# A change to a kernel

A Trainium2 kernel in raw Bass. Each change is traced through the code before it is run; then its result is given, and at the end why.

## The inputs

From the reference program:

~~~python
D_MODEL = 1024
BATCH = 1
SEQ = 128
DEPTH = 1
DEC_BATCH = 1
DEC_SEQ = 1024
PAST_LEN = 128
GRID_W = 64
CONV_WIDTH = D_MODEL // 2
MLSTM_HEADS = 4
MLSTM_DH = (D_MODEL // 2) // MLSTM_HEADS
MLSTM_W = MLSTM_HEADS * MLSTM_DH
MLSTM_CHUNK = 64
N_DIRS = 2
IN_COLS = 3 * CONV_WIDTH + 4 * MLSTM_W + 2 * N_DIRS * MLSTM_HEADS
PEER_HEADS = 8
PEER_DQ = 256
PEER_NKEYS = 128
PEER_N = PEER_NKEYS * PEER_NKEYS
PEER_TOPK = 16
PEER_BLOCK = 128
EPS = 1e-6
kernel_name = 'hymba_shortconv_bimlstm_peer_dit_step'
_drawn_inputs = setup_inputs
def setup_inputs(seed: int = 0) -> dict:
    key = jax.random.key(seed)
    ks = jax.random.split(key, 24)
    nrm = jax.random.normal
    D = D_MODEL
    f = jnp.float32
    return {
        'x_prompt': nrm(ks[0], (BATCH, SEQ, D), f),
        'x_sample': nrm(ks[1], (DEC_BATCH, DEC_SEQ, D), f),
        'state_C': 0.5 * nrm(ks[2], (DEC_BATCH, DEPTH, N_DIRS, MLSTM_HEADS, MLSTM_DH, MLSTM_DH), f),
        'state_n': 0.5 * nrm(ks[3], (DEC_BATCH, DEPTH, N_DIRS, MLSTM_HEADS, MLSTM_DH), f),
        'state_m': nrm(ks[4], (DEC_BATCH, DEPTH, N_DIRS, MLSTM_HEADS), f),
        'c': nrm(ks[5], (DEC_BATCH, D), f),
        'c_ctx': nrm(ks[6], (D,), f),
        'w_ada': 0.5 * D ** -0.5 * nrm(ks[7], (DEPTH, D, 6 * D), f),
        'b_ada': 0.01 * nrm(ks[8], (DEPTH, 6 * D), f),
        'g_norm1': 1.0 + 0.01 * nrm(ks[9], (DEPTH, D), f),
        'w_in': D ** -0.5 * nrm(ks[10], (DEPTH, D, IN_COLS), f),
        'b_igate': 0.1 * nrm(ks[11], (DEPTH, N_DIRS, MLSTM_HEADS), f),
        'b_fgate': 3.0 + 0.1 * nrm(ks[12], (DEPTH, N_DIRS, MLSTM_HEADS), f),
        'conv_w': 3.0 ** -0.5 * nrm(ks[13], (DEPTH, 3, CONV_WIDTH), f),
        'conv_b': 0.01 * nrm(ks[14], (DEPTH, CONV_WIDTH), f),
        'g_mlstm': 1.0 + 0.01 * nrm(ks[15], (DEPTH, MLSTM_HEADS, MLSTM_DH), f),
        'w_out': D ** -0.5 * nrm(ks[16], (DEPTH, D, D), f),
        'g_norm2': 1.0 + 0.01 * nrm(ks[17], (DEPTH, D), f),
        'peer_wq': D ** -0.5 * nrm(ks[18], (DEPTH, D, PEER_HEADS * PEER_DQ), f),
        'peer_k1': (PEER_DQ // 2) ** -0.5 * nrm(ks[19], (DEPTH, PEER_NKEYS, PEER_DQ // 2), f),
        'peer_k2': (PEER_DQ // 2) ** -0.5 * nrm(ks[20], (DEPTH, PEER_NKEYS, PEER_DQ // 2), f),
        'peer_u': D ** -0.5 * nrm(ks[21], (DEPTH, PEER_N, D), f),
        'peer_v': 0.3 * nrm(ks[22], (DEPTH, PEER_N, D), f),
        'g_final': 1.0 + 0.01 * nrm(ks[23], (D,), f),
    }
def setup_inputs(seed=0):
    import zlib
    import numpy as np
    out = dict(_drawn_inputs(seed))
    spreads = {}
    factors = {'state_C': 33.956,
     'state_n': 51.495,
     'state_m': 22.08,
     'g_norm1': 2.841,
     'conv_b': 44.738,
     'g_mlstm': 64.0,
     'g_norm2': 60.64,
     'g_final': 32.042}
    for name, (base, spread) in spreads.items():
        noise = np.random.default_rng([zlib.crc32(name.encode()), seed]).standard_normal(out[name].shape)
        drawn = base * np.exp(spread * noise) if base else spread * noise
        out[name] = __import__('jax').numpy.asarray(drawn.astype(out[name].dtype))
    for name, factor in factors.items():
        out[name] = (out[name] * factor).astype(out[name].dtype)
    return out
~~~

## The kernel

This version passes the check below. Parts that the changes do not touch are left out, as marked.

~~~python
from contextlib import ExitStack
import concourse.bass as bass
from concourse import mybir
ALU = mybir.AluOpType
ACT = mybir.ActivationFunctionType
F32 = mybir.dt.float32
U32 = mybir.dt.uint32
X = mybir.AxisListType.X
P = 128
D = 1024
KC = D // P
NT = 9
TOK = NT * P
BANK = 512
HEADS = 4
DH = 128
GRID = 64
PH = 8
TOPK = 16
KEYS = 128
EPS = 1e-6
LOW = -1.0e30
DROPPED = -3.0e38
KINDS = 7
CG, XG, BG, Q, K, V, OG = range(KINDS)
SPANS = [(0, 512), (512, 1024), (1024, TOK)]
def carry_wait(nc, t, engine):
    spot = t["carry"]
    if engine == "act":
        nc.scalar.copy(spot[:, 0:1], t["ident"][:, 0:1])
    elif engine == "pool":
        return nc.gpsimd.tensor_tensor(spot[:, 1:2], t["ident"][:, 0:1], t["ident"][:, 0:1], ALU.add)
    else:
        nc.vector.memset(spot[:, 2:3], 0.0)
def modulation_stage(nc, ctx, t, ident, hT, started):
    PIECES, SLOTS = 12, 4
    FIRST = 2 * D // BANK
    FULL, MODS = 2, 3
    ROWS = 3 * 32 + 2
    HALF = KC // 2
    with ExitStack() as own:
        def sb(name, shape):
            return own.enter_context(nc.sbuf_tensor(name, shape, F32))
        def psum(name, shape):
            return own.enter_context(nc.psum_tensor(name, shape, F32))
        def sem(name):
            return ctx.enter_context(nc.semaphore(name))
        wada = sb("wada", [P, SLOTS, KC, BANK])
        cond, silu = sb("cond", [P, KC, 2]), sb("silu", [P, KC, 2])
        mod = sb("mod", [P, PIECES, P])
        xt, square, st = sb("xt", [P, NT, D]), sb("square", [P, D]), sb("st", [P, NT, 4])
        g1, gain, shift = sb("g1", [P, KC]), sb("gain", [P, KC, 2]), sb("shift", [P, KC, 2])
        diag = sb("rstd_diag", [P, FULL, P])
        ps_mod, ps_col = [psum(f"ps_mod{j}", [P, BANK]) for j in range(MODS)], psum("ps_col", [P, FIRST, P])
        ps = [psum(f"psn{j}", [P, KC, P]) for j in range(FULL)]
        cond_in, bias_in, g1_in = sem("cond_in"), sem("bias_in"), sem("g1_in")
        piece_in = [sem(f"piece_in{j}") for j in range(SLOTS)]
        x_in = [sem(f"x_in{i}") for i in range(NT)]
        mod_zeroed, ps_zeroed, silu_done = sem("mod_zeroed"), sem("ps_zeroed"), sem("silu_done")
        piece_used, biased, columns_done = sem("piece_used"), sem("biased"), sem("columns_done")
        gain_ready, meansq, rooted, scaled = sem("gain_ready"), sem("meansq"), sem("rooted"), sem("scaled")
        turned, low_evicted, high_evicted = sem("turned"), sem("low_evicted"), sem("high_evicted")
        mod_out = sem("mod_out")
        def condition(i):
            return min(i, 1)
        def place(i, k):
            return hT[:, k, i * P:(i + 1) * P]
        with nc.Block() as block:
            @block.sync
            def _(sp):
                sp.dma_start(cond[:], t["cond"]).then_inc(cond_in, 16)
                def load_piece(j):
                    if j >= SLOTS:
                        sp.wait_ge(piece_used, j - SLOTS + 1)
                    sp.dma_start(wada[:, j % SLOTS], t["w_ada"][j]).then_inc(piece_in[j % SLOTS], 16)
                def load_x(i):
                    sp.dma_start(xt[:, i], t["x"][i]).then_inc(x_in[i], 16)
                load_piece(0)
                load_piece(1)
                sp.dma_start(g1[:], t["g_norm1"]).then_inc(g1_in, 16)
                load_x(0)
                sp.wait_ge(mod_zeroed, 1)
                b_rows = t["b_ada"].rearrange("(j q n) -> q j n", q=4, n=P)
                for q in range(4):
                    sp.dma_start(mod[32 * q:32 * q + 2], b_rows[q].partition_broadcast(2)).then_inc(bias_in, 16)
                load_piece(2)
                load_x(1)
                load_piece(3)
                for i in range(2, NT):
                    load_x(i)
                for j in range(FIRST, PIECES):
                    load_piece(j)
                sp.wait_ge(biased, PIECES)
                mod_rows = t["mod"].rearrange("c (j q n) -> q c j n", q=4, n=P)
                for q in range(4):
                    sp.dma_start(mod_rows[q], mod[32 * q:32 * q + 2]).then_inc(mod_out, 16)
                sp.wait_ge(mod_out, 64)
            @block.gpsimd
            def _(pool):
                nc.gpsimd.memset(mod[:], 0.0).then_inc(mod_zeroed, 1)
                nc.gpsimd.memset(ident[:], 1.0)
                pool.drain()
                nc.gpsimd.affine_select(out=ident[:], in_=ident[:], compare_op=ALU.is_equal, fill=0.0,
                                        base=0, pattern=[[-1, P]], channel_multiplier=1).then_inc(started, 1)
            @block.scalar
            def _(act):
                act.wait_ge(cond_in, 16)
                nc.scalar.activation(silu[:], cond[:], ACT.Silu).then_inc(silu_done, 1)
                def root(i):
                    act.wait_ge(meansq, i + 1)
                    nc.scalar.activation(st[:, i, 2:3], st[:, i, 1:2], ACT.Sqrt).then_inc(rooted, 1)
                def evict_low(i):
                    act.wait_ge(turned, i + 1)
                    c = condition(i)
                    for k in range(HALF):
                        last = nc.scalar.activation(place(i, k), ps[i % FULL][:, k], ACT.Identity,
                                                    bias=shift[:, k, c:c + 1], scale=gain[:, k, c:c + 1])
                    last.then_inc(low_evicted, 1)
                for i in range(FULL):
                    root(i)
                act.wait_ge(gain_ready, 1)
                for i in range(NT):
                    evict_low(i)
                    if i + FULL < NT:
                        root(i + FULL)
            @block.tensor
            def _(pe):
                def multiply(j):
                    pe.wait_ge(piece_in[j % SLOTS], 16 * (j // SLOTS) + 16)
                    if j >= MODS:
                        pe.wait_ge(biased, j - MODS + 1)
                    for k in range(KC):
                        for q in range(4):
                            last = nc.tensor.matmul(ps_mod[j % MODS][32 * q:32 * q + 2, 0:P], silu[:, k, :],
                                                    wada[:, j % SLOTS, k, q * P:(q + 1) * P],
                                                    start=(k == 0), stop=(k == KC - 1))
                    last.then_inc(piece_used, 1)
                def turn(i):
                    pe.wait_ge(scaled, i + 1)
                    if i >= FULL:
                        pe.wait_ge(low_evicted, i - FULL + 1)
                        pe.wait_ge(high_evicted, i - FULL + 1)
                    for k in range(KC):
                        last = nc.tensor.matmul(ps[i % FULL][:, k], xt[:, i, k * P:(k + 1) * P], diag[:, i % FULL],
                                                start=True, stop=True)
                    last.then_inc(turned, 1)
                pe.wait_ge(ps_zeroed, MODS)
                pe.wait_ge(silu_done, 1)
                multiply(0)
                multiply(1)
                turn(0)
                multiply(2)
                turn(1)
                multiply(3)
                for j in range(FIRST):
                    pe.wait_ge(biased, j + 1)
                    last = nc.tensor.transpose(ps_col[:, j, 0:ROWS], mod[0:ROWS, j, :], ident[0:ROWS, 0:ROWS])
                last.then_inc(columns_done, 1)
                for i in range(FULL, NT):
                    turn(i)
                    multiply(i + FIRST - FULL)
                for j in range(NT + FIRST - FULL, PIECES):
                    multiply(j)
            @block.vector
            def _(dve):
                def bias(j):
                    dve.wait_ge(piece_used, j + 1)
                    nc.vector.tensor_tensor(mod[0:ROWS, j, :], ps_mod[j % MODS][0:ROWS, 0:P], mod[0:ROWS, j, :],
                                            ALU.add).then_inc(biased, 1)
                def scale(i):
                    dve.wait_ge(x_in[i], 16)
                    nc.vector.tensor_tensor_reduce(out=square[:], in0=xt[:, i], in1=xt[:, i], scale=1.0,
                                                   scalar=0.0, op0=ALU.mult, op1=ALU.add, accum_out=st[:, i, 0:1])
                    dve.drain()
                    nc.vector.tensor_scalar(st[:, i, 1:2], st[:, i, 0:1], 1.0 / D, EPS, ALU.mult,
                                            ALU.add).then_inc(meansq, 1)
                    dve.wait_ge(rooted, i + 1)
                    nc.vector.reciprocal(st[:, i, 3:4], st[:, i, 2:3])
                    dve.drain()
                    if i >= FULL:
                        dve.wait_ge(turned, i - FULL + 1)
                    nc.vector.tensor_scalar(diag[:, i % FULL], ident[:], st[:, i, 3:4], None,
                                            ALU.mult).then_inc(scaled, 1)
                def evict_high(i):
                    dve.wait_ge(turned, i + 1)
                    c = condition(i)
                    for k in range(HALF, KC):
                        last = nc.vector.tensor_scalar(place(i, k), ps[i % FULL][:, k], gain[:, k, c:c + 1],
                                                       shift[:, k, c:c + 1], ALU.mult, ALU.add)
                    last.then_inc(high_evicted, 1)
                for j in range(MODS):
                    nc.vector.memset(ps_mod[j][:, 0:P], 0.0).then_inc(ps_zeroed, 1)
                dve.wait_ge(started, 1)
                dve.wait_ge(bias_in, 64)
                bias(0)
                bias(1)
                scale(0)
                bias(2)
                scale(1)
                bias(3)
                dve.wait_ge(g1_in, 16)
                dve.wait_ge(columns_done, 1)
                for j in range(2):
                    ks = slice(4 * j, 4 * j + 4)
                    column = ps_col[:, j, :].rearrange("p (q r) -> p q r", r=32)[:, :, 0:2]
                    nc.vector.tensor_copy(shift[:, ks], column)
                for j in range(2):
                    ks = slice(4 * j, 4 * j + 4)
                    column = ps_col[:, 2 + j, :].rearrange("p (q r) -> p q r", r=32)[:, :, 0:2]
                    nc.vector.scalar_tensor_tensor(out=gain[:, ks], in0=column, scalar=1.0,
                                                   in1=g1[:, ks].unsqueeze(2).to_broadcast([P, 4, 2]),
                                                   op0=ALU.add, op1=ALU.mult)
                dve.drain()
                nc.vector.memset(t["carry"][:, 2:3], 0.0).then_inc(gain_ready, 1)
                for i in range(NT):
                    evict_high(i)
                    if i + FULL < NT:
                        scale(i + FULL)
                        bias(i + FIRST)
                for j in range(NT + FIRST - FULL, PIECES):
                    bias(j)
def mod_vector(t, cond, v):
    return t["mod"][cond, v * D:(v + 1) * D].partition_broadcast(P)
PROLOGUE = HANDED_ON = ("q", "v", "k")
BODY = ["ktok", "og", "vtok", "s", "u0", "a0", "cg", "kv0", "xg", "num0", "u1", "a1", "k", "kv1", "bg",
        "num1", "q", "v", "hT"]
NJ = len(BODY)
PROJ = {"cg": CG, "xg": XG, "bg": BG, "q": Q, "k": K, "v": V, "og": OG}
def region_of(name):
    return BODY.index(name) % 2
def left_out(h, name, region=None):
    if not isinstance(h, int) or h < HEADS - 1:
        return 0
    return sum(BODY.index(x) < BODY.index(name) and region in (None, region_of(x)) for x in HANDED_ON)
def job_done(h, name):
    return h * NJ + (len(PROLOGUE) + BODY.index(name) + 1 - left_out(h, name))
def region_free(h, name):
    r, j = region_of(name), BODY.index(name)
    before = sum(region_of(x) == r for x in PROLOGUE) + sum(region_of(x) == r for x in BODY[:j])
    return r, h * sum(region_of(x) == r for x in BODY) + (1 + before - left_out(h, name, r))
def region_free_first(name):
    return region_of(name), 1 + sum(region_of(x) == region_of(name) for x in PROLOGUE[:PROLOGUE.index(name)])
def evicted(h, name):
    r, value = region_free(h, name)
    return r, value + 1
def mixer_stage(nc, ctx, t, ident, hT, wo, gfin, wo_in, started):
    W = DH + 1
    with ExitStack() as own:
        def sb(name, shape):
            return own.enter_context(nc.sbuf_tensor(name, shape, F32))
        def sem(name):
            return ctx.enter_context(nc.semaphore(name))
        w = sb("w", [P, KINDS, KC, P])
        qT, kT, vT, og = (sb(n, [P, TOK]) for n in ("qT", "kT", "vT", "ogT"))
        ktok = sb("ktok", [P, NT, P])
# ... lines 256 to 266 left out
        den = sb("den", [P, 2, NT])
        rows = sb("rows", [HEADS, 2, TOK])
        ones = sb("ones", [HEADS, P])
        new = sb("new", [P, 2, W])
        mixed = sb("mixed_rows", [P, 2, TOK])
        conv = sb("conv", [P, 4, 4])
        gm = sb("gm", [P, HEADS])
        neg_u, decay = sb("neg_u", [HEADS, 2, TOK]), sb("decay", [HEADS, 2, TOK])
        cols, masks = sb("cols", [P, 2, 2, NT, HEADS]), sb("masks", [P, 2, P])
        wg, gb, m0 = sb("wg", [P, KC, P]), sb("gb", [P, 1]), sb("m0", [HEADS, 2])
        keep, low, top = (sb(n, [HEADS, TOK]) for n in ("keep", "low", "top"))
        ends, newm = sb("ends", [HEADS, 3, NT]), sb("newm", [HEADS, 2])
        def lent(tensor):
            return tensor[0:HEADS].rearrange("h c n -> h (c n)")
        gi, gf = [u[0:HEADS, :], y[0:HEADS, :]], [lent(qa), lent(kw)]
        lg, bsum = [lent(hsum), lent(sT)], lent(seen)
        gmb, em = rows, mixed[0:HEADS]
        chunks = lambda a: a.rearrange("h (c n) -> h c n", c=NT)
        ps_cols = own.enter_context(nc.psum_tensor("psgc", [P, BANK], F32))
        region = [own.enter_context(nc.psum_tensor(f"region{r}", [P, 3 * BANK], F32)) for r in range(2)]
        w_in = [sem(f"w_in{k}") for k in range(KINDS)]
        small_in = sem("small_in")
        jobs_done, free = sem("jobs_done"), [sem("region_free0"), sem("region_free1")]
        masked, exped = sem("masked"), sem("exped")
        weighted, ready = sem("k_weighted"), sem("seen_ready")
        h_ready, rooted = sem("h_ready"), sem("h_rooted")
        meansq, state_in = sem("h_meansq"), [sem("state_in0"), sem("state_in1")]
        new_ready, new_out = sem("new_ready"), [sem("new_out0"), sem("new_out1")]
        combined = sem("combined")
        mixed_out = [sem("conv_out"), sem("mlstm_out")]
        g_in, g_proj, g_forget, g_log = sem("g_in"), sem("g_proj"), sem("g_forget"), sem("g_log")
        g_args, g_exp, g_turned, cols_ready = sem("g_args"), sem("g_exp"), sem("g_turned"), sem("cols_ready")
        g_masks, g_out = sem("g_masks"), sem("g_out")
        def wait_evicted(eng, h, name):
            r, value = evicted(h, name)
            eng.wait_ge(free[r], value)
        def reg(name):
            return region[region_of(name)]
        def toks(name):
            return reg(name)[:, 0:TOK]
        def tiles(name):
            return reg(name)[:, 0:TOK].rearrange("p (c n) -> p c n", c=NT)
        def wide(name):
            return reg(name)[:].rearrange("p (b n) -> p b n", b=3)[:, :, 0:3 * W].rearrange(
                "p b (c n) -> p b c n", c=3)
        def wide_at(name, c):
            return reg(name)[:, (c // 3) * BANK + (c % 3) * W:(c // 3) * BANK + (c % 3 + 1) * W]
        with nc.Block() as block:
            @block.sync
            def _(sp):
                for tensor, name in ((wg, "w_gate"), (gb, "b_gate"), (m0, "m0")):
                    sp.dma_start(tensor[:], t[name]).then_inc(g_in, 16)
                def load_w(h, name):
                    sp.dma_start(w[:, PROJ[name]], t["w_in"][h, PROJ[name]]).then_inc(w_in[PROJ[name]], 16)
                def store_new(h, d):
                    sp.wait_ge(new_ready, h * 2 + (d + 1))
                    sp.dma_start(t["new_C"][d, h], new[:, d, 0:DH]).then_inc(new_out[d], 16)
                    sp.dma_start(t["new_n"][d, h], new[:, d, DH:W]).then_inc(new_out[d], 16)
                def store_mixed(h, g, name):
                    wait_evicted(sp, h, name)
                    sp.dma_start(t["cat"][:, :, g * HEADS + h, :].rearrange("n p c -> p n c"),
                                 mixed[:, g].rearrange("p (n c) -> p n c", n=NT)).then_inc(mixed_out[g], 16)
                for name in (*PROLOGUE, "og"):
                    load_w(0, name)
                sp.dma_start(conv[:], t["conv"]).then_inc(small_in, 16)
                sp.dma_start(gm[:], t["g_mlstm"]).then_inc(small_in, 16)
                sp.dma_start(states[:, 1], t["state"][0, 0]).then_inc(state_in[0], 16)
                for name in ("cg", "xg", "bg"):
                    load_w(0, name)
                for j, name in enumerate(PROLOGUE):
                    sp.wait_ge(jobs_done, j + 1)
                    load_w(1, name)
                sp.wait_ge(g_args, 2)
                sp.dma_start(t["new_m"], newm[:]).then_inc(g_out, 16)
                for h in range(HEADS):
                    for name in BODY:
                        to = h + (2 if name in HANDED_ON else 1)
                        if name in PROJ and to < HEADS:
                            sp.wait_ge(jobs_done, job_done(h, name))
                            load_w(to, name)
                        if name in ("bg", "hT"):
                            store_mixed(h, int(name == "hT"), name)
                        if name in ("kv0", "kv1"):
                            store_new(h, int(name[-1]))
                        elif name == "num0":
                            sp.wait_ge(jobs_done, job_done(h, "num0"))
                            sp.dma_start(states[:, NT - 1], t["state"][1, h]).then_inc(state_in[1], 16)
                        elif name == "num1" and h < HEADS - 1:
                            sp.wait_ge(jobs_done, job_done(h, "num1"))
                            sp.dma_start(states[:, 1], t["state"][0, h + 1]).then_inc(state_in[0], 16)
                        elif name == "bg" and h == HEADS - 1:
                            sp.wait_ge(jobs_done, job_done(h, "bg"))
                            for a in range(2):
                                sp.dma_start(wo[:, :, a * BANK:(a + 1) * BANK],
                                             t["w_out"][:, :, a * BANK:(a + 1) * BANK]).then_inc(wo_in[a], 16)
                            sp.dma_start(gfin, t["g_final"].partition_broadcast(P)).then_inc(wo_in[1], 16)
                sp.wait_ge(g_out, 16)
                for d in range(2):
                    sp.wait_ge(new_out[d], 32 + 32 * HEADS)
                    sp.wait_ge(mixed_out[d], 16 + 16 * HEADS)
            @block.gpsimd
            def _(pool):
                nc.gpsimd.memset(ones[:], 1.0)
                nc.gpsimd.memset(vtok[:, :, DH:W], 1.0).then_inc(free[1 - region_of("v")], 1)
                nc.gpsimd.memset(masks[:], 1.0)
                pool.drain()
                nc.gpsimd.affine_select(out=masks[:, 0], in_=masks[:, 0], compare_op=ALU.is_ge, fill=0.0,
                                        base=0, pattern=[[1, P]], channel_multiplier=-1)
                nc.gpsimd.affine_select(out=masks[:, 1], in_=masks[:, 1], compare_op=ALU.is_ge, fill=0.0,
                                        base=0, pattern=[[-1, P]], channel_multiplier=1)
                pool.drain()
                nc.gpsimd.memset(t["junk"][:, 0:1], 1.0).then_inc(g_masks, 1)
                for d in range(2):
                    nc.gpsimd.memset(t["junk"][:, 1 + d:2 + d], 1.0).then_inc(new_out[d], 32)
                    nc.gpsimd.memset(t["junk"][:, 3 + d:4 + d], 1.0).then_inc(mixed_out[d], 16)
            @block.tensor
            def _(pe):
                pe.wait_ge(g_in, 48)
                for a, b in SPANS:
                    for k in range(KC):
                        last = nc.tensor.matmul(region[region_of("v")][:, a:b], wg[:, k, :], hT[:, k, a:b],
                                                start=(k == 0), stop=(k == KC - 1))
                last.then_inc(g_proj, 1)
                def project(name, head, free_at):
                    pe.wait_ge(w_in[PROJ[name]], head * 16 + 16)
                    pe.wait_ge(free[free_at[0]], free_at[1])
                    for k in range(KC):
                        for a, b in SPANS:
                            last = nc.tensor.matmul(reg(name)[:, a:b], w[:, PROJ[name], k, :], hT[:, k, a:b],
                                                    start=(k == 0), stop=(k == KC - 1))
                    last.then_inc(jobs_done, 1)
# ... lines 398 to 411 left out
                    def take(name):
                        r, value = region_free(h, name)
                        pe.wait_ge(free[r], value)
                    def project_own(name):
                        project(name, h, region_free(h, name))
                    def project_next(name):
                        if not isinstance(h, int):
                            project(name, h + 1, region_free(h, name))
                    def turn(name, src):
                        for c in range(NT):
                            last = nc.tensor.transpose(tiles(name)[:, c], src[:, c * P:(c + 1) * P], ident[:])
                        last.then_inc(jobs_done, 1)
# ... lines 424 to 433 left out
                    def spread_rows(d):
                        pe.wait_ge(masked, h * 2 + (d + 1))
                        for kind, name in enumerate((f"u{d}", f"a{d}")):
                            take(name)
                            for a, b in SPANS:
                                last = nc.tensor.matmul(reg(name)[:, a:b], ones[:], rows[:, kind, a:b],
                                                        start=True, stop=True)
                            last.then_inc(jobs_done, 1)
                    def outer(d):
                        pe.wait_ge(weighted, h * 2 + (d + 1))
                        take(f"kv{d}")
                        for c in range(NT):
                            last = nc.tensor.matmul(wide_at(f"kv{d}", c), kw[:, c, :], vtok[:, c, :],
                                                    start=True, stop=True)
                        last.then_inc(jobs_done, 1)
# ... lines 449 to 475 left out
                        last = nc.tensor.transpose(tiles("hT")[:, c], hsum[:, c, :], ident[:])
# ... lines 477 to 484 left out
            def _(act):
                EVICT = {"q": (qT, float(DH) ** -0.5), "k": (kT, 1.0), "v": (vT, 1.0)}
                def evict_first(name):
                    out, scale = EVICT[name]
                    act.wait_ge(jobs_done, PROLOGUE.index(name) + 1)
                    nc.scalar.activation(out[:], toks(name), ACT.Copy, scale=scale).then_inc(free[region_of(name)], 1)
                def gate_exps(d):
                    act.wait_ge(g_args, d + 1)
                    nc.scalar.activation(decay[:, d], decay[:, d], ACT.Exp)
                    nc.scalar.activation(em[:, d], em[:, d], ACT.Exp).then_inc(g_exp, 1)
                act.wait_ge(g_forget, 1)
                for step in ((ACT.Abs, 1.0, 0.0), (ACT.Exp, -1.0, 0.0), (ACT.Ln, 1.0, 1.0)):
                    func, scale, bias = step
                    for d in range(2):
                        nc.scalar.activation(lg[d], gf[d] if func == ACT.Abs else lg[d], func, scale=scale, bias=bias)
                    act.drain()
                nc.scalar.copy(t["carry"][:, 0:1], ident[:, 0:1]).then_inc(g_log, 1)
                evict_first("q")
                gate_exps(0)
# ... lines 504 to 509 left out
                def body(h):
                    def evict(name, out, src, func=ACT.Copy, scale=1.0):
                        act.wait_ge(jobs_done, job_done(h, name))
                        nc.scalar.activation(out, src, func, scale=scale).then_inc(free[region_of(name)], 1)
                    def evict_next(name):
                        if not isinstance(h, int):
                            out, scale = EVICT[name]
                            evict(name, out[:], toks(name), scale=scale)
# ... lines 518 to 521 left out
                    def exps(d):
                        wait_evicted(act, h, f"u{d}")
                        nc.scalar.activation(seen[:], seen[:], ACT.Exp).then_inc(exped, 1)
                        evict(f"a{d}", qa[:], tiles(f"a{d}"))
                    def copy_num(d):
                        if d:
                            act.wait_ge(combined, h * 2 + 2 + 1)
                        act.wait_ge(jobs_done, job_done(h, f"num{d}"))
                        for b in range(3):
                            last = nc.scalar.copy(num[:, 3 * b:3 * b + 3, :], wide(f"num{d}")[:, b])
                        last.then_inc(free[region_of(f"num{d}")], 1)
# ... lines 533 to 547 left out
            def _(dve):
# ... lines 549 to 554 left out
                nc.vector.memset(chunks(low[:])[:, :, 0:1], LOW)
                dve.wait_ge(g_in, 48)
                dve.wait_ge(g_proj, 1)
                for n, out in ((2, gf[0]), (3, gf[1]), (0, gi[0]), (1, gi[1])):
                    at = 32 * n
                    last = nc.vector.tensor_scalar(out, region[region_of("v")][at:at + HEADS, 0:TOK],
                                                   gb[at:at + HEADS, :], None, ALU.add)
                    if n == 3:
                        dve.drain()
                        nc.vector.memset(t["carry"][:, 2:3], 0.0).then_inc(g_forget, 1)
                last.then_inc(free[region_of("v")], 1)
                dve.wait_ge(g_log, 1)
                for d in range(2):
                    nc.vector.scalar_tensor_tensor(out=gf[d], in0=gf[d], scalar=0.0, in1=lg[d], op0=ALU.min,
# ... lines 569 to 607 left out
                def body(h):
                    def mask_rows(d):
                        if d:
                            dve.wait_ge(jobs_done, job_done(h, "a0"))
                        for kind, src in enumerate((neg_u, decay)):
                            last = nc.vector.tensor_scalar(rows[:, kind], src[:, d], ident[0:HEADS, bass.ds(h, 1)],
                                                           None, ALU.mult)
                        last.then_inc(masked, 1)
                    def arguments(d):
                        dve.wait_ge(jobs_done, job_done(h, f"u{d}"))
                        for c in range(NT):
                            last = nc.vector.tensor_scalar(seen[:, c, :], tiles(f"u{d}")[:, c],
                                                           cols[:, d, 0, c, bass.ds(h, 1)], 0.0, ALU.add, ALU.min)
                        last.then_inc(free[region_of(f"u{d}")], 1)
# ... lines 622 to 702 left out
                    nc.vector.tensor_tensor(hsum[:], hsum[:], den[:, 0, :].unsqueeze(2).to_broadcast([P, NT, P]),
                                            ALU.mult).then_inc(h_ready, 1)
                    dve.wait_ge(jobs_done, job_done(h, "hT"))
                    dve.wait_ge(mixed_out[1], h * 16 + 16)
                    nc.vector.scalar_tensor_tensor(out=mixed[:, 1], in0=toks("hT"), scalar=gm[:, bass.ds(h, 1)],
                                                   in1=og[:], op0=ALU.mult, op1=ALU.mult)\
                        .then_inc(free[region_of("hT")], 1)
                with dve.Fori(0, HEADS - 1) as h:
                    body(h)
                body(HEADS - 1)
def peer_stage(nc, ctx, t, ident, wo, gfin, wo_in, started):
    RING = 8
    DIAG = 2
    UNIT = TOPK
    GROUP = 2
    GROUPS = UNIT // GROUP
    CHOOSE_AFTER, SOFTEN_AFTER = (2, 3, 4), 5
    TAKE_AFTER = 3
    MIX_UNITS, MIX_AFTER = (1, 2, 3, 4), 5
    NEXT_UNIT, RESIDUAL_AFTER, MODULATE_AFTER = 5, 5, 7
    TURN_UNIT, TURN_AFTER = 6, 3
    with ExitStack() as own:
        def sb(name, shape, dt=F32):
            return own.enter_context(nc.sbuf_tensor(name, shape, dt))
        def psum(name, shape):
            return own.enter_context(nc.psum_tensor(name, shape, F32))
        def sem(name):
            return ctx.enter_context(nc.semaphore(name))
# ... lines 731 to 754 left out
        diag = sb("diag", [P, DIAG, P])
        st, next_st = sb("p_st", [P, 4]), sb("next_st", [P, 4])
# ... lines 757 to 762 left out
        normed, turned, h2T_ready, handed = sem("h2_ready"), sem("h2_turned"), sem("h2T_ready"), sem("handed")
# ... lines 764 to 771 left out
        U_T = PH * UNIT
        G_T = PH * GROUPS
        with nc.Block() as block:
            @block.sync
            def _(sp):
                sp.dma_start(cat, t["cat"][0]).then_inc(cat_in, 16)
                sp.dma_start(next_x[:], t["x"][0]).then_inc(x_in, 16)
                sp.dma_start(g2, t["g_norm2"].partition_broadcast(P)).then_inc(context_in, 16)
                for vector, v in ((gate1_c, 2), (gain_c, 4), (shift_c, 3)):
                    sp.dma_start(vector, mod_vector(t, 0, v)).then_inc(context_in, 16)
                sp.dma_start(wq[:, :, 0:2 * P], t["wq"][:, :, 0:2 * P]).then_inc(first_in, 16)
                sp.dma_start(keys[:], t["keys"]).then_inc(first_in, 16)
                for vector, v in ((gate1, 2), (gain, 4), (shift, 3)):
                    sp.dma_start(vector[:], mod_vector(t, 1, v)).then_inc(latent_in, 16)
                sp.dma_start(wq[:, :, 2 * P:], t["wq"][:, :, 2 * P:]).then_inc(fixed_in, 16)
                with sp.Fori(0, NT) as i:
                    sp.wait_ge(acc_read, i + 1)
                    sp.dma_start(gate2[:], t["mod"][(i + 7) // 8, 5 * D:6 * D].partition_broadcast(P))\
                        .then_inc(gate2_in, 16)
                    after = (i + 2) * (NT - 1) // NT
                    sp.wait_ge(handed, i + 1)
                    sp.dma_start(next_x[:], t["x"][after]).then_inc(x_in, 16)
                    sp.wait_ge(turned, i + 1)
                    sp.dma_start(cat, t["cat"][after]).then_inc(cat_in, 16)
                    sp.wait_ge(y_ready, i + 1)
                    sp.dma_start(t["y"][i], x1[:]).then_inc(y_out, 16)
                sp.wait_ge(y_out, 16 + 16 * NT)
            @block.gpsimd
            def _(pool):
                nc.gpsimd.iota(iota[:], pattern=[[1, TOPK]], base=0, channel_multiplier=0,
                               allow_small_or_imprecise_dtypes=True)
                nc.gpsimd.memset(t["junk"][:, 0:1], 0.0).then_inc(carried, 1)
                nc.gpsimd.memset(t["junk"][:, 1:2], 0.0).then_inc(summed, RING)
                pool.drain()
                nc.gpsimd.memset(t["junk"][:, 2:3], 0.0).then_inc(y_out, 16)
                nc.gpsimd.memset(t["junk"][:, 3:4], 0.0).then_inc(acc_read, 1)
                with pool.Fori(0, NT) as i:
                    for h in range(PH):
                        for k in range(UNIT):
                            if k % GROUP == 0:
                                pool.wait_ge(chosen, i * PH + (h + 1))
                                pool.wait_ge(summed, i * U_T + (h * UNIT + k + GROUP))
                                pool.sem_inc(carried, 1)
                            nc.gpsimd.indirect_dma_start(
                                out=uv[:, k % RING, :], out_offset=None, in_=t["uv"],
                                in_offset=bass.IndirectOffsetOnAxis(ap=expert[:, h % 2, k:k + 1], axis=0),
                            ).then_inc(rows_in[k % RING], 16)
            @block.tensor
            def _(pe):
                def query(i, h):
                    if h in (0, PH):
                        pe.wait_ge(h2T_ready, i + (1 if h == 0 else 2))
                    c = h % PH
                    for half in range(2):
                        for k in range(KC):
                            last = nc.tensor.matmul(ps_q[:, half, :], wq[:, k, (2 * c + half) * P:(2 * c + half + 1) * P],
                                                    h2T[:, k, :], start=(k == 0), stop=(k == KC - 1))
                    last.then_inc(q_done, 1)
                def score(i, h):
                    pe.wait_ge(q_copied, i * PH + (h + 1))
                    if not isinstance(i, int):
                        pe.wait_ge(s_copied, i * PH + h)
                    for half in range(2):
                        last = nc.tensor.matmul(ps_s[:, half, :], qs[:, half, :], keys[:, half, :], start=True, stop=True)
                    last.then_inc(s_done, 1)
                def mix_quarter(n, quarter):
                    a, part = divmod(quarter, 2)
                    if quarter == 0:
                        pe.wait_ge(cat_in, n * 16 + 16)
                        if not isinstance(n, int):
                            pe.wait_ge(mix_read, n)
                    for k in range(part * KC // 2, (part + 1) * KC // 2):
                        last = nc.tensor.matmul(mix[:, a * BANK:(a + 1) * BANK], cat[:, k, :],
                                                wo[:, k, a * BANK:(a + 1) * BANK], start=(k == 0),
                                                stop=(k == KC - 1))
                    if part:
                        last.then_inc(mixed, 1)
                def turn(n):
                    pe.wait_ge(normed, n + 1)
                    if not isinstance(n, int):
                        pe.wait_ge(h2T_ready, n)
                    for k in range(KC):
                        last = nc.tensor.transpose(ps_t[:, k * P:(k + 1) * P], next_h[:, k * P:(k + 1) * P], ident[:])
                    last.then_inc(turned, 1)
                for quarter in range(4):
                    pe.wait_ge(wo_in[quarter // 2], 16 + 16 * (quarter // 2))
                    mix_quarter(0, quarter)
                turn(0)
# ... lines 860 to 885 left out
            def _(act):
                def query(i, h):
                    act.wait_ge(q_done, i * PH + (h + 1))
                    if h or not isinstance(i, int):
                        act.wait_ge(chosen, i * PH + h)
                    nc.scalar.copy(qs[:], ps_q[:]).then_inc(q_copied, 1)
                def scores(i, h):
                    act.wait_ge(s_done, i * PH + (h + 1))
                    nc.scalar.copy(sc[:], ps_s[:]).then_inc(s_copied, 1)
                def soften(i, h):
                    act.wait_ge(chosen, i * PH + (h + 1))
                    nc.scalar.activation(ex[:, h % 2], best[:], ACT.Exp, bias=low[:],
                                         accum_out=z[:, h % 2:h % 2 + 1]).then_inc(softened, 1)
                def root_next(n):
                    act.wait_ge(next_meansq, n + 1)
                    nc.scalar.activation(next_st[:, 2:3], next_st[:, 1:2], ACT.Sqrt).then_inc(next_rooted, 1)
                def evict_h2T(n):
                    act.wait_ge(turned, n + 1)
                    nc.scalar.copy(h2T[:], ps_t[:].rearrange("p (k n) -> p k n", k=KC)).then_inc(h2T_ready, 1)
                root_next(0)
                evict_h2T(0)
                query(0, 0)
                scores(0, 0)
                soften(0, 0)
                with act.Fori(0, NT) as i:
                    for h in range(PH):
                        for g in range(GROUPS):
                            ks = slice(g * GROUP, (g + 1) * GROUP)
                            act.wait_ge(dotted, i * G_T + (h * GROUPS + g + 1))
                            nc.scalar.activation(gelu[:, h % 2, ks], dot[:, h % 2, ks], ACT.Gelu).then_inc(gelued, 1)
                            act.wait_ge(weighed, i * G_T + (h * GROUPS + g + 1))
                            for k in range(g * GROUP, (g + 1) * GROUP):
                                act.wait_ge(summed, i * U_T + (h * UNIT + k + 1 + RING - DIAG))
                                nc.scalar.activation(diag[:, k % DIAG, :], ident[:], ACT.Copy,
                                                     scale=wt[:, h % 2, k:k + 1]).then_inc(diagonal, 1)
                            if g == 0:
                                query(i, h + 1)
                            if g == 1:
                                scores(i, h + 1)
                            if g == SOFTEN_AFTER:
                                soften(i, h + 1)
                            if h == NEXT_UNIT and g == RESIDUAL_AFTER + 1:
                                root_next(i + 1)
                            if h == TURN_UNIT and g == TURN_AFTER + 1:
                                evict_h2T(i + 1)
                    act.wait_ge(p_meansq, i + 1)
                    nc.scalar.activation(st[:, 2:3], st[:, 1:2], ACT.Sqrt).then_inc(p_rooted, 1)
            @block.vector
            def _(dve):
# ... lines 935 to 985 left out
                def weigh(i, h, g):
                    ks = slice(g * GROUP, (g + 1) * GROUP)
                    if g == 0:
                        dve.wait_ge(softened, i * PH + (h + 1))
                        nc.vector.reciprocal(rz[:, h % 2:h % 2 + 1], z[:, h % 2:h % 2 + 1])
                        dve.drain()
                    dve.wait_ge(gelued, i * G_T + (h * GROUPS + g + 1))
                    nc.vector.scalar_tensor_tensor(out=wt[:, h % 2, ks], in0=gelu[:, h % 2, ks],
                                                   scalar=rz[:, h % 2:h % 2 + 1], in1=ex[:, h % 2, ks],
                                                   op0=ALU.mult, op1=ALU.mult).then_inc(weighed, 1)
                def residual(n, gate1):
                    dve.wait_ge(mixed, n * 2 + 2)
                    nc.vector.tensor_tensor(next_h[:], mix[:], gate1, ALU.mult).then_inc(mix_read, 1)
                    dve.drain()
                    dve.wait_ge(x_in, n * 16 + 16)
                    nc.vector.tensor_tensor(next_x[:], next_x[:], next_h[:], ALU.add)
                    dve.drain()
                    nc.vector.tensor_tensor_reduce(out=next_h[:], in0=next_x[:], in1=next_x[:], scale=1.0, scalar=0.0,
                                                   op0=ALU.mult, op1=ALU.add, accum_out=next_st[:, 0:1])
                    dve.drain()
                    nc.vector.tensor_scalar(next_st[:, 1:2], next_st[:, 0:1], 1.0 / D, EPS, ALU.mult, ALU.add)\
                        .then_inc(next_meansq, 1)
                def modulate(n, gain, shift):
                    dve.wait_ge(next_rooted, n + 1)
                    nc.vector.reciprocal(next_st[:, 3:4], next_st[:, 2:3])
                    dve.drain()
                    nc.vector.scalar_tensor_tensor(out=next_h[:], in0=next_x[:], scalar=next_st[:, 3:4], in1=gain,
                                                   op0=ALU.mult, op1=ALU.mult)
                    dve.drain()
                    nc.vector.tensor_tensor(next_h[:], next_h[:], shift, ALU.add).then_inc(normed, 1)
# ... lines 1016 to 1022 left out
                CHOICE = (choose_halves, choose_sums, choose_experts)
# ... lines 1024 to 1063 left out
def build(nc, t):
    with ExitStack() as ctx:
        def sb(name, shape):
            return ctx.enter_context(nc.sbuf_tensor(name, shape, F32))
        ident = sb("ident", [P, P])
        t["junk"], t["tock"], t["carry"] = sb("junk", [P, 8]), sb("tock", [P, 2]), sb("carry", [P, 3])
        t["ident"] = ident
        started = ctx.enter_context(nc.semaphore("started"))
        place = sb("hT_then_w_out", [P, KC * TOK])
        hT = place[:].rearrange("p (k n) -> p k n", k=KC)
        wo = place[:, 0:KC * D].rearrange("p (k n) -> p k n", k=KC)
        gfin = place[:, KC * D:(KC + 1) * D]
        wo_in = [ctx.enter_context(nc.semaphore(f"wo_in{a}")) for a in range(2)]
        modulation_stage(nc, ctx, t, ident, hT, started)
        mixer_stage(nc, ctx, t, ident, hT, wo, gfin, wo_in, started)
        peer_stage(nc, ctx, t, ident, wo, gfin, wo_in, started)
def layouts(i):
    import numpy as np
    a = {k: np.asarray(v) for k, v in i.items()}
    w_in = a["w_in"][0]
    def spread(g):
        wide = np.zeros(g.shape[:-1] + (32,), g.dtype)
        wide[..., :HEADS] = g
        return wide.reshape(g.shape[:-2] + (P,))
    out = {
        "x": np.concatenate([a["x_prompt"].reshape(1, P, D), a["x_sample"].reshape(NT - 1, P, D)]),
        "cond": np.stack([a["c_ctx"], a["c"][0]]).reshape(2, KC, P).transpose(2, 1, 0),
        "w_ada": a["w_ada"][0].reshape(KC, P, 12, 512).transpose(2, 1, 0, 3),
        "b_ada": a["b_ada"][0],
        "g_norm1": a["g_norm1"][0].reshape(KC, P).T, "g_norm2": a["g_norm2"][0], "g_final": a["g_final"],
        "w_in": w_in[:, :3584].reshape(KC, P, KINDS, HEADS, P)[:, :, [1, 2, 0, 3, 4, 5, 6]].transpose(3, 2, 1, 0, 4),
        "w_gate": spread(w_in[:, 3584:].reshape(KC, P, 4, HEADS)).transpose(1, 0, 2),
        "b_gate": spread(np.stack([a["b_igate"][0], a["b_fgate"][0]]).reshape(4, HEADS))[:, None],
        "m0": a["state_m"][0, 0].T,
        "state": np.concatenate([a["state_C"][0, 0], a["state_n"][0, 0][..., None]], axis=-1),
        "conv": np.concatenate([a["conv_w"][0], a["conv_b"]]).reshape(4, 4, P).transpose(2, 1, 0),
        "g_mlstm": a["g_mlstm"][0].T,
        "w_out": a["w_out"][0].reshape(KC, P, D).transpose(1, 0, 2),
        "wq": a["peer_wq"][0].reshape(KC, P, PH * 2 * P).transpose(1, 0, 2),
        "keys": np.stack([a["peer_k1"][0], a["peer_k2"][0]]).transpose(2, 0, 1),
        "uv": np.concatenate([a["peer_u"][0], a["peer_v"][0]], axis=-1),
    }
    return {k: np.ascontiguousarray(v) for k, v in out.items()}
OUTS = {"y": (NT, P, D), "new_C": (2, HEADS, DH, DH), "new_n": (2, HEADS, DH, 1), "new_m": (HEADS, 2)}
SCRATCH = {"mod": (2, 6 * D), "cat": (NT, P, 2 * HEADS, P)}
def kernel(**inputs):
# ... lines 1110 to 1113 left out
    t = {k: nc.dram_tensor(f"in_{k}", a.shape, F32, kind="ExternalInput").ap() for k, a in arrays.items()}
    t.update({k: nc.dram_tensor(f"out_{k}", s, F32, kind="ExternalOutput").ap() for k, s in OUTS.items()})
    t.update({k: nc.dram_tensor(f"scratch_{k}", s, F32).ap() for k, s in SCRATCH.items()})
# ... lines 1117 to 1123 left out
~~~

## The check

Each version is built for the chip and then run in the instruction-level simulator with its race detector on. The run must end, and the outputs must be finite and agree with the reference within bounds. A version can fail by a data race, a semaphore race, a deadlock, NaN or inf, wrong values, a read of memory that it has not written, or a refusal by the build. The simulator fills memory that was never written with NaN and refuses most reads of bytes that still belong to an earlier tile.

## Change 1, to the kernel above

~~~diff
--- before.py
+++ after.py
@@ -32,7 +32,7 @@
         return nc.gpsimd.tensor_tensor(spot[:, 1:2], t["ident"][:, 0:1], t["ident"][:, 0:1], ALU.add)
     else:
         nc.vector.memset(spot[:, 2:3], 0.0)
-def modulation_stage(nc, ctx, t, ident, hT, started):
+def modulation_stage(nc, ctx, t, ident, hT, gates, g_in, started):
     PIECES, SLOTS = 12, 4
     FIRST = 2 * D // BANK
     FULL, MODS = 2, 3
@@ -50,7 +50,7 @@
         mod = sb("mod", [P, PIECES, P])
         xt, square, st = sb("xt", [P, NT, D]), sb("square", [P, D]), sb("st", [P, NT, 4])
         g1, gain, shift = sb("g1", [P, KC]), sb("gain", [P, KC, 2]), sb("shift", [P, KC, 2])
-        diag = sb("rstd_diag", [P, FULL, P])
+        diag = sb("rstd_diag", [P, NT, P])
         ps_mod, ps_col = [psum(f"ps_mod{j}", [P, BANK]) for j in range(MODS)], psum("ps_col", [P, FIRST, P])
         ps = [psum(f"psn{j}", [P, KC, P]) for j in range(FULL)]
         cond_in, bias_in, g1_in = sem("cond_in"), sem("bias_in"), sem("g1_in")
@@ -88,6 +88,8 @@
                 load_piece(3)
                 for i in range(2, NT):
                     load_x(i)
+                for tensor, name in zip(gates, ("w_gate", "b_gate", "m0")):
+                    sp.dma_start(tensor[:], t[name]).then_inc(g_in, 16)
                 for j in range(FIRST, PIECES):
                     load_piece(j)
                 sp.wait_ge(biased, PIECES)
@@ -116,13 +118,13 @@
                         last = nc.scalar.activation(place(i, k), ps[i % FULL][:, k], ACT.Identity,
                                                     bias=shift[:, k, c:c + 1], scale=gain[:, k, c:c + 1])
                     last.then_inc(low_evicted, 1)
-                for i in range(FULL):
+                for i in range(3):
                     root(i)
                 act.wait_ge(gain_ready, 1)
                 for i in range(NT):
                     evict_low(i)
-                    if i + FULL < NT:
-                        root(i + FULL)
+                    if i + 3 < NT:
+                        root(i + 3)
             @block.tensor
             def _(pe):
                 def multiply(j):
@@ -141,7 +143,7 @@
                         pe.wait_ge(low_evicted, i - FULL + 1)
                         pe.wait_ge(high_evicted, i - FULL + 1)
                     for k in range(KC):
-                        last = nc.tensor.matmul(ps[i % FULL][:, k], xt[:, i, k * P:(k + 1) * P], diag[:, i % FULL],
+                        last = nc.tensor.matmul(ps[i % FULL][:, k], xt[:, i, k * P:(k + 1) * P], diag[:, i],
                                                 start=True, stop=True)
                     last.then_inc(turned, 1)
                 pe.wait_ge(ps_zeroed, MODS)
@@ -177,9 +179,7 @@
                     dve.wait_ge(rooted, i + 1)
                     nc.vector.reciprocal(st[:, i, 3:4], st[:, i, 2:3])
                     dve.drain()
-                    if i >= FULL:
-                        dve.wait_ge(turned, i - FULL + 1)
-                    nc.vector.tensor_scalar(diag[:, i % FULL], ident[:], st[:, i, 3:4], None,
+                    nc.vector.tensor_scalar(diag[:, i], ident[:], st[:, i, 3:4], None,
                                             ALU.mult).then_inc(scaled, 1)
                 def evict_high(i):
                     dve.wait_ge(turned, i + 1)
@@ -195,9 +195,10 @@
                 bias(0)
                 bias(1)
                 scale(0)
+                scale(1)
                 bias(2)
-                scale(1)
                 bias(3)
+                scale(2)
                 dve.wait_ge(g1_in, 16)
                 dve.wait_ge(columns_done, 1)
                 for j in range(2):
@@ -214,11 +215,10 @@
                 nc.vector.memset(t["carry"][:, 2:3], 0.0).then_inc(gain_ready, 1)
                 for i in range(NT):
                     evict_high(i)
-                    if i + FULL < NT:
-                        scale(i + FULL)
-                        bias(i + FIRST)
-                for j in range(NT + FIRST - FULL, PIECES):
-                    bias(j)
+                    if i + 3 < NT:
+                        scale(i + 3)
+                    if i:
+                        bias(i + 3)
 def mod_vector(t, cond, v):
     return t["mod"][cond, v * D:(v + 1) * D].partition_broadcast(P)
 PROLOGUE = HANDED_ON = ("q", "v", "k")
@@ -243,7 +243,7 @@
 def evicted(h, name):
     r, value = region_free(h, name)
     return r, value + 1
-def mixer_stage(nc, ctx, t, ident, hT, wo, gfin, wo_in, started):
+def mixer_stage(nc, ctx, t, ident, hT, gates, g_in, wo, gfin, wo_in, started):
     W = DH + 1
     with ExitStack() as own:
         def sb(name, shape):
@@ -273,7 +273,7 @@
         gm = sb("gm", [P, HEADS])
         neg_u, decay = sb("neg_u", [HEADS, 2, TOK]), sb("decay", [HEADS, 2, TOK])
         cols, masks = sb("cols", [P, 2, 2, NT, HEADS]), sb("masks", [P, 2, P])
-        wg, gb, m0 = sb("wg", [P, KC, P]), sb("gb", [P, 1]), sb("m0", [HEADS, 2])
+        wg, gb, m0 = gates
         keep, low, top = (sb(n, [HEADS, TOK]) for n in ("keep", "low", "top"))
         ends, newm = sb("ends", [HEADS, 3, NT]), sb("newm", [HEADS, 2])
         def lent(tensor):
@@ -294,7 +294,7 @@
         new_ready, new_out = sem("new_ready"), [sem("new_out0"), sem("new_out1")]
         combined = sem("combined")
         mixed_out = [sem("conv_out"), sem("mlstm_out")]
-        g_in, g_proj, g_forget, g_log = sem("g_in"), sem("g_proj"), sem("g_forget"), sem("g_log")
+        g_proj, g_forget, g_log = sem("g_proj"), sem("g_forget"), sem("g_log")
         g_args, g_exp, g_turned, cols_ready = sem("g_args"), sem("g_exp"), sem("g_turned"), sem("cols_ready")
         g_masks, g_out = sem("g_masks"), sem("g_out")
         def wait_evicted(eng, h, name):
@@ -314,8 +314,6 @@
         with nc.Block() as block:
             @block.sync
             def _(sp):
-                for tensor, name in ((wg, "w_gate"), (gb, "b_gate"), (m0, "m0")):
-                    sp.dma_start(tensor[:], t[name]).then_inc(g_in, 16)
                 def load_w(h, name):
                     sp.dma_start(w[:, PROJ[name]], t["w_in"][h, PROJ[name]]).then_inc(w_in[PROJ[name]], 16)
                 def store_new(h, d):
@@ -1074,8 +1072,12 @@
         wo = place[:, 0:KC * D].rearrange("p (k n) -> p k n", k=KC)
         gfin = place[:, KC * D:(KC + 1) * D]
         wo_in = [ctx.enter_context(nc.semaphore(f"wo_in{a}")) for a in range(2)]
-        modulation_stage(nc, ctx, t, ident, hT, started)
-        mixer_stage(nc, ctx, t, ident, hT, wo, gfin, wo_in, started)
+        g_in = ctx.enter_context(nc.semaphore("g_in"))
+        with ExitStack() as early:
+            gates = [early.enter_context(nc.sbuf_tensor(name, shape, F32))
+                     for name, shape in (("wg", [P, KC, P]), ("gb", [P, 1]), ("m0", [HEADS, 2]))]
+            modulation_stage(nc, ctx, t, ident, hT, gates, g_in, started)
+            mixer_stage(nc, ctx, t, ident, hT, gates, g_in, wo, gfin, wo_in, started)
         peer_stage(nc, ctx, t, ident, wo, gfin, wo_in, started)
 def layouts(i):
     import numpy as np
~~~

### Trace

1. The diff, hunk by hunk.
 - `modulation_stage` gains parameters `gates, g_in`.
 - `rstd_diag` grows from `FULL`=2 slots to `NT`=9.
 - The sync queue of the modulation block issues three gate loads between `load_x(8)` and `load_piece(4)`, each adding 16 to `g_in`.
 - ACT runs `root(0..2)` before `gain_ready`, then `root(i + 3)` after `evict_low(i)`.
 - The `turn` matmul reads `diag[:, i]`.
 - `scale` loses its wait on `turned` and writes `diag[:, i]`.
 - The DVE prelude becomes bias 0, bias 1, scale 0, scale 1, bias 2, bias 3, scale 2.
 - The DVE loop runs `scale(i + 3)`, and `bias(i + 3)` for i ≥ 1; the tail loop goes.
 - `mixer_stage` takes `gates` and `g_in` from outside and loses its own tensors, semaphore and loads.
 - `build` allocates `wg`, `gb`, `m0` in `early`, around both stages, and `g_in` in `ctx`.

2. Space in the modulation stage, per partition. `wada` is 4·8·512·4 = 65536, `xt` 36864, `hT_then_w_out` 36864, `mod` 6144, `square` 4096, `diag` now 4608, `ident` 512, gates about 4108, and the rest under 1 KiB. The sum is near 159,000 bytes, far below the roughly 208 KiB usable. The mixer holds the same tensors as before, in another order, so its total does not grow. PSUM is untouched: 3 + 1 + 2·2 = 8 banks.

3. Does removing `dve.wait_ge(turned, i - FULL + 1)` expose a diagonal that PE still reads? The write is `diag[:, i]` with i from 0 to 8, in nine slots, and each index is written once. PE reads slot i after `pe.wait_ge(scaled, i + 1)`. No slot is reused, so there is no write-after-read left to guard. The removed wait guarded nothing else that `scale` touches: `xt[:, i]` and `st[:, i]` are per-tile.

4. `square` is shared by all `scale` calls, and scale 0 and scale 1 are now adjacent. After the reduce of scale 0 comes `dve.drain()`, then the wait on `rooted`, then another drain, before scale 1's reduce. The Trainium skill's VectorE page warns that a same-engine read-after-write needs more than the pipeline flush. Here the drain follows the producer, and the accumulator `st[:, i, 0:1]` is read after it. The reciprocal into `st[:, i, 3:4]` is also drained before its use as a scalar.

5. Startup progress. ACT does silu, root 0, root 1, root 2, then waits on `gain_ready`. Root 2 needs `meansq` ≥ 3, from scale 2, which DVE issues before `columns_done`. Scale 2 then needs `rooted` ≥ 3, from root 2, which ACT issues before its wait on `gain_ready`. `x_in[2]` is loaded with no `piece_used` wait before it, since pieces 0 to 3 are below `SLOTS`.
 PE runs multiply 0, multiply 1, turn 0 (`scaled` 1), multiply 2, turn 1 (`scaled` 2), multiply 3 (`biased` ≥ 1), then transposes needing `biased` up to 4. DVE reaches bias 2 after scale 1, which needs no PE work, and multiply 2 needs only `scaled` 1. Bias 3 needs `piece_used` 4. Everything advances.

6. Loop, first trips. At i=0 DVE evicts high half 0 (`turned` 1). Scale 3 needs `rooted` 4, which ACT gives after `evict_low(0)`. PE's turn 2 needs `scaled` 3 (already issued) and both eviction counts ≥ 1. Multiply 4 then needs `biased` ≥ 2 and piece 4, whose load needs `piece_used` ≥ 1. At i=1 DVE evicts 1, runs scale 4, then bias 4, which needs `piece_used` 5. Multiply 4 sits behind turn 2 only, and that needs just the evictions of trip 0.

7. Middle trip i=4. `evict_high(4)` needs turn 4, which requires `scaled` 5 (scale 4, trip 1) and evictions ≥ 3. PE also passes multiply 5 before turn 4, needing `biased` ≥ 3. Scale 7 needs root 7, after `evict_low(4)`. Bias 7 needs multiply 7, behind turn 5, which needs `scaled` 6 (trip 2) and evictions ≥ 4, all earlier than the bias. No cycle.

8. Last trips. Scale 8 is in trip 5, and turn 8 needs `scaled` 9 and evictions ≥ 7. Trip 7 runs bias 10; multiply 10 follows turn 8, whose eviction count of 7 is met by trip 6. Trip 8 evicts 8 and runs bias 11, behind multiply 11, which needs `biased` ≥ 9 from trip 5. Piece 11 loads after `piece_used` ≥ 8. The biases are 0 to 3 and then 4 to 11, twelve in all, so `sp.wait_ge(biased, PIECES)` is met.

9. PSUM banks. Does a later bias let PE overwrite an unread bank? Bias j reads `ps_mod[j % 3]`, and multiply j+3 waits `biased` ≥ j+1, with biases still issued in order of j. For j=4, multiply 7 waits for 5. The low and high halves of `ps[i % 2]` are 4·512 bytes each, hence in separate banks for ACT and DVE. No new bank sharing appears.

10. Gate loads. The `zip` order matches the shapes: `wg`, `gb`, `m0`. The three destinations sit outside both stages' own allocations, so no modulation or mixer tensor overlays them. PE and DVE in the mixer still wait with `wait_ge(g_in, 48)`, the full sum of three 16s. The Trainium skill's DMA page says only the full increment means that the data landed; 48 is reached only when all three are complete. `g_in` has no other visible increment and no intermediate wait.

11. Does PE lose an ordering, since `g_in` used to be raised by loads issued after the modulation block? It can now be met earlier, and PE then reads `hT` and writes `region` over old PSUM. The old chain went through sync, which waited for `biased` 12, but ACT's `evict_low(8)` had no semaphore path to sync either, and `low_evicted` 9 is never waited on. Pool's `memset` of `vtok` also reuses memory without any `g_in` wait. The block boundary therefore already had to order all engines, and PE crosses it as well. Gate DMAs still flying across it touch only gate bytes.

12. Lifetime. `early` closes after the mixer block, so the peer stage may reuse those bytes only after another block boundary, and the waits on 48 put the DMA writes before the mixer's end. Printed readers of `wg` and `gb` follow the wait. The reads of `m0` are in omitted lines, and nothing printed suggests that they moved. The omitted parts of `body` and `kernel` are not altered by the diff.

13. Weighing. No fault was found in counts, order, space or reuse. The riskiest new access is PE's early gate projection, where `g_in` may already be satisfied. It is closed by `pe.wait_ge(g_in, 48)` for the weights and by the block boundary for `hT`. The undrained diagonal writes are closed by nine separate slots and `pe.wait_ge(scaled, i + 1)`. The forecast is that the version passes.

Verdict before the run: it passes the check (chance of passing: 92 in 100).

### Result

The version passed the check. It also gave the right result on a Trainium2 chip.

## Why change 1 passed

A near version deadlocked:

~~~text
DeadlockException: Deadlock detected!
simulate(): machine quiescent with 6 timeline(s) still parked — deadlock:
  Core 0: DVE waits for ACT, ACT waits for DVE.
  The program has branches, so an instruction said to be still to come may never run.
  Core 0: DVE is stuck at I-719 (Reciprocal, kernel.py:180): rooted (Sem128) is 2 and must be >= 3. ACT I-118 (Activation, kernel.py:113) would add 1, but comes 5 instructions after I-112, where ACT is stuck; 6 more instructions would add to it.
[cut]
~~~

From that version to this one:

~~~diff
--- before.py
+++ after.py
@@ -119,11 +119,11 @@
                                                     bias=shift[:, k, c:c + 1], scale=gain[:, k, c:c + 1])
                     last.then_inc(low_evicted, 1)
-                for i in range(FULL):
+                for i in range(3):
                     root(i)
                 act.wait_ge(gain_ready, 1)
                 for i in range(NT):
                     evict_low(i)
-                    if i + FULL < NT:
-                        root(i + FULL)
+                    if i + 3 < NT:
+                        root(i + 3)
             @block.tensor
             def _(pe):
~~~

The easiest place to break was the start of the modulation stage. DVE now issues `scale(2)` before the gain work that ends in `.then_inc(gain_ready, 1)`. Inside `scale(2)`, `dve.wait_ge(rooted, i + 1)` asks for 3. ACT must therefore issue `root(2)` before `act.wait_ge(gain_ready, 1)`, and `for i in range(3):` does that. `root(2)` needs only `meansq` 3, which `scale(2)` raises just before its wait. Afterwards `root(i + 3)` follows `evict_low(i)`, matching DVE's `scale(i + 3)` after `evict_high(i)`.

The near version kept `for i in range(FULL):` with `FULL` = 2. ACT gave two roots and then parked on `gain_ready`. The message does not name what I-112 waits for, but it says that ACT waits for DVE, and `act.wait_ge(gain_ready, 1)` is the first wait after `root(1)`; DVE raises that semaphore only after `scale(2)`. The message shows DVE at the Reciprocal with `rooted` 2 against 3. The missing add, I-118, lies 5 instructions past the place where ACT is stuck, behind `evict_low(0)`. Its "6 more instructions" fit `root(3)` to `root(8)`. The rule comes from the code and the message: each engine's waits are met in program order, so an increment behind a wait cannot feed that wait.

The dropped wait on `turned` is safe, because `diag[:, i]` has nine slots, each written once.

The trace in hindsight. The forecast was right. Step 5 decided it: root 2 is issued before ACT's `gain_ready` wait, and the near version's deadlock is the absence of exactly that. Recounted without a difference: the byte sum near 159,000, evictions 3 for turn 4 and 7 for turn 8, `biased` 9 for multiply 11, twelve biases, and 48 on `g_in`. Steps 11 and 12 rest partly on the block boundary ordering all engines, which is inferred from the passing code, and step 12 on left-out readers of `m0`. The pass settles, for the simulator, the earlier `g_in` and the lifetime of the gate tensors. The chip run gave the right result too, but one right result does not prove those orders.

To carry over. When one engine's software pipeline is deepened by a stage before a handshake, count the partner engine's increments issued before its own wait in that handshake, and check that its prologue and loop offset grew by the same amount.
